# A change to a kernel

A Trainium2 kernel in Tile. Each change is traced through the code before it is run; then its result is given, and at the end why.

## The inputs

From the reference program:

~~~python
D_MODEL = 1024
BATCH = 1
SEQ = 256
DEPTH = 2
GRID_W = 64
CTX_LEN = 256
N_MIXERS = 3
N_MOD = 9
NORM_EPS = 1e-6
D_FF = 2816
FFT_GROUPS = 8
FFT_GROUP_W = D_MODEL // FFT_GROUPS
RET_HEADS = D_MODEL // 256
RET_DK = D_MODEL // RET_HEADS
RET_DV = 2 * RET_DK
RET_HK = RET_HEADS * RET_DK
RET_HV = RET_HEADS * RET_DV
RET_CHUNK = 128
ROPE_BASE = 10000.0
ROPE_FREQS = RET_DK // 4
S5_GROUP = 16
S5_GROUPS = D_MODEL // S5_GROUP
S5_STATE = 64
S5_DT_MIN = 0.001
S5_DT_MAX = 0.1
S5_C_STD = 0.5
N_FNET = (DEPTH + 2) // N_MIXERS
N_RET = (DEPTH + 1) // N_MIXERS
N_S5 = DEPTH // N_MIXERS
D_MIX = D_MODEL
SSD_INNER = D_MIX // 2
SSD_HEAD_DIM = 64
SSD_HEADS = SSD_INNER // SSD_HEAD_DIM
SSD_GROUPS = 2
SSD_STATE = 128
SSD_CONV = 4
SSD_CHUNK = 128
SSD_XBC = SSD_INNER + 2 * SSD_GROUPS * SSD_STATE
POOL_WIDTH = D_MIX // 4
POOL_GROUPS = 4
POOL_GROUP_DIM = POOL_WIDTH // POOL_GROUPS
ATTN_WIDTH = D_MIX - SSD_INNER - POOL_WIDTH
ATTN_HEAD_DIM = 64
ROPE_THETA = 500000.0
def setup_inputs(seed=0):
    out = dict(first_inputs(seed))
    for name, value in second_inputs(seed + 1).items():
        if name != "x":
            out[name + "_2"] = value
    return out
def setup_inputs(seed=0):
    import zlib
    import numpy as np
    out = dict(_drawn_inputs(seed))
    spreads = {}
    factors = {'norm_g': 3.113, 'conv_b_2': 4.713, 'd_skip_2': 2.803}
    for name, (base, spread) in spreads.items():
        noise = np.random.default_rng([zlib.crc32(name.encode()), seed]).standard_normal(out[name].shape)
        drawn = base * np.exp(spread * noise) if base else spread * noise
        out[name] = jnp.asarray(drawn.astype(out[name].dtype))
    for name, factor in factors.items():
        out[name] = (out[name] * factor).astype(out[name].dtype)
    return out
~~~

## The kernel

This version passes the check below. Parts that the changes do not touch are left out, as marked.

~~~python
import math
from contextlib import ExitStack, contextmanager
import numpy as np
import concourse.bass as bass
import concourse.tile as tile
from concourse import mybir
from concourse._compat import with_exitstack
F32 = mybir.dt.float32
F32R = mybir.dt.float32r
I32 = mybir.dt.int32
AF = mybir.ActivationFunctionType
OP = mybir.AluOpType
D = 1024
KC = 8
SEQ = 256
CTX = 256
DFF = 2816
# ... lines 18 to 24 stand in the diff
    n = np.arange(256)
    out = {}
    tri = (p[:, None] <= p[None, :]).astype(f32)
    msk = np.where(p[None, :] <= p[:, None], 0.0, -1e30).astype(f32)
# ... lines 29 to 58 left out
def tile_two_blocks(ctx: ExitStack, tc: tile.TileContext, a: dict, out: bass.AP, dbg=None):
    nc = tc.nc
    dbg = dbg or {}
    V, A, PE, GP = nc.vector, nc.scalar, nc.tensor, nc.gpsimd
    seq = [0]
    def tl(pool, shape, dt=F32, tag="t", bufs=None):
        seq[0] += 1
        kw = {} if bufs is None else {"bufs": bufs}
        return pool.tile(shape, dt, name=f"{tag}_{seq[0]}", tag=tag, **kw)
    cst = ctx.enter_context(tc.tile_pool(name="cst", bufs=1))
    res = ctx.enter_context(tc.tile_pool(name="res", bufs=1))
    wp = ctx.enter_context(tc.tile_pool(name="wp", bufs=3))
    sm = ctx.enter_context(tc.tile_pool(name="sm", bufs=2))
# ... lines 72 to 74 left out
    def ps(tag="ps"):
        return spare.pop(tag, None) or tl(pp, [128, 512], F32, tag, banks[tag])
    NOSYNC = mybir.DependencyInfo(mybir.DependencyClass.NoSync, mybir.DependencyReason.DATA)
    class Order:
        def __init__(self):
            self.last = None
        def __call__(self, i):
            i = i.ins
            if self.last is not None:
                tc.add_manual_dep(i, self.last.name, NOSYNC, reason="order")
            self.last = i
    @contextmanager
    def behind(*last):
        with ExitStack() as st:
            for o in last:
                o = o.last if isinstance(o, Order) else o
                if o is not None:
                    st.enter_context(tc.issue_after(o))
            yield
# ... lines 94 to 97 left out
    ident = tl(cst, [128, 128], F32, "ident")
    tri = tl(cst, [128, 4, 128], F32, "tri")
    TRI = tri[:, 0, :]
    MASK3 = tri[:, 1:4, :].rearrange("p a b -> p (a b)")
    invd = tl(cst, [128, 128], F32, "invd")
    inv512 = tl(cst, [128, 128], F32, "inv512")
    epsc = tl(cst, [128, 1], F32, "epsc")
# ... lines 105 to 110 stand in the diff
         ("ng", a["norm_g"].rearrange("l j (k p) -> (l j k) p", p=128))],
        [("bm1", a["b_mod"][1].rearrange("(k p) -> k p", p=128)),
         ("fg", a["final_norm_g"].rearrange("(k p) -> k p", p=128)),
         ("psc", a["pool_scale_2"].rearrange("l (k p) -> (l k) p", p=128)),
         ("sn", a["ssd_norm_2"].rearrange("l (k p) -> (l k) p", p=128)),
         ("cb", a["conv_b_2"].rearrange("l (k p) -> (l k) p", p=128))],
# ... lines 117 to 124 left out
        for nm, ap in plan[i]:
            eng.dma_start(t[at:at + ap.shape[0], :], ap)
            at += ap.shape[0]
    def vec_cols(i, t):
        base = sum(sum(ap.shape[0] for _, ap in part) for part in plan[:i])
        at = 0
        for nm, ap in plan[i]:
            cols[nm] = base + at
            at += ap.shape[0]
        p = ps()
        PE.transpose(p[:, :at], t[:at, :], ident[:at, :at])
        V.tensor_copy(VEC[:, base:base + at], p[:, :at])
# ... lines 137 to 174 stand in the diff
                PE.matmul(o, ll if i == 1 else lh, rl if i == 2 else rh, start=start and i == 0, stop=stop and i == 2)
    def mm3(o, l, r, start, stop):
        (lh, ll), (rh, rl) = l, r
        PE.matmul(o, lh, rh, start=start, stop=False)
        PE.matmul(o, ll, rh, start=False, stop=False)
        return PE.matmul(o, lh, rl, start=False, stop=stop)
# ... lines 181 to 185 left out
    def rsqrt_(y, ms, n=2):
# ... lines 187 to 190 left out
        for _ in range(3):
# ... lines 192 to 194 left out
        A.activation(y, p, AF.Sqrt, bias=epsc)
# ... lines 196 to 199 left out
        for _ in range(n):
            order(PE.matmul(o, ident, ident, start=True, stop=True))
    def bcast(y, p=None, order=lambda i: None):
        p = ps()[:, :256] if p is None else p
        for t in range(2):
            order(PE.transpose(p[:, t * 128:(t + 1) * 128], y[:, t:t + 1].to_broadcast([128, 128]), ident))
        rb = tl(sm, [128, 256], F32, "rb", 3)
        A.copy(rb, p)
# ... lines 208 to 215 stand in the diff
            self.order, self.squares = Order(), Order()
        def add(self, x):
            i, self.i = self.i, self.i + 1
            new = i in (0, self.cut, self.n - 1)
            if self.room:
                s = self.room[i]
            else:
                s = tl(sm, [128, 256], F32, "sqacc", 2) if i == 0 else tl(sm, [128, 256], F32, "tmp", 6)
            self.squares(A.activation(s, x, AF.Square))
            if new:
                self.sums.append(s)
            else:
                e = GP if self.i <= self.slow else V
                self.order(e.tensor_tensor(self.sums[-1], self.sums[-1], s, OP.add))
        def cols(self, p, inv=invd, root=False, order=lambda i: None):
            for j, x in enumerate(self.sums):
                for t in range(2):
                    order(PE.matmul(p[:, t:t + 1], x[:, t * 128:(t + 1) * 128], inv[:, 0:1],
                                    start=(j == 0 and t == 0), stop=(j == len(self.sums) - 1 and t == 1)))
            y = tl(sm, [128, 2], F32, "rstd")
            if root:
                rsqrt_root(y, p[:, :2])
                return y
            ms = tl(sm, [128, 2], F32, "ms")
            V.tensor_scalar(ms, p[:, :2], EPS, None, OP.add)
            rsqrt_(y, ms)
            return y
        def rstd(self, tag="ps", inv=invd, root=False, idle=(0, 0, 0)):
# ... lines 244 to 247 left out
            order, nxt = Order(), ps(tag)
# ... lines 249 to 251 left out
            rb = bcast(y, p[:, 256:512], order)
            busy(order, nxt[:, :128], idle[2])
            spare[tag] = nxt
            return y, rb
    def root_ready(x):
        A.activation(tl(sm, [128, 1], F32, "dummy", 1), x, AF.Sqrt, scale=0.0, bias=epsc)
    MODU = {}
# ... lines 259 to 282 stand in the diff
            A.copy(e, p[:, :256])
            for j in range(2):
                PE.transpose(p[:, 256 + j * 128:256 + (j + 1) * 128], e[:, j * 128:(j + 1) * 128], ident)
            r = tl(sm, [128, 2, 8], F32, "modr")
            V.tensor_reduce(r[:, :, :2 * n], p[:, 256:512].rearrange("p (j q s) -> p j s q", j=2, q=4)[:, :, 0:2 * n, :],
                            axis=mybir.AxisListType.X, op=OP.add)
            for i, (l, u) in enumerate(self.units):
                bm = vc(f"bm{l}", 2 * u, 2)
                t = MODU[l, u] = tl(cst, [128, 2, 2], F32, f"mod{l}_{u}")
                V.tensor_tensor(t, r[:, :, 2 * i:2 * i + 2], bm[:, :, None].to_broadcast([128, 2, 2]), OP.add)
                m, k = u // 4, u % 4 * 2
                if m % 3 == 1:
                    g = vc("ng", (l * 3 + m // 3) * 8 + k, 2)
                    V.scalar_tensor_tensor(t, t, 1.0, g[:, :, None].to_broadcast([128, 2, 2]), OP.add, OP.mult)
                elif m in (2, 8):
                    V.tensor_scalar(t, t, 0.5, None, OP.mult)
# ... lines 299 to 313 stand in the diff
    x1_cm = tc.tile_pool(name="x1", bufs=1)
# ... lines 315 to 321 stand in the diff
        for k0 in range(0, len(ks), 2):
            if s == 0 and k0 == 4:
                mid[:] = [ov.last, oa.last]
            two = ks[k0:k0 + 2]
            xn, xs = {}, {}
            for k in two:
                xn[k] = tl(sm, [128, 256], F32, "tmp", 6)
                ov(V.tensor_tensor(xn[k], h[k][:, b:e], rb, OP.mult))
# ... lines 330 to 340 stand in the diff
        nc.sync.dma_start(ident, a["eye"])
        vt = [tl(fp, [128, 4, 128], F32, f"g{NBLK - 1}"), tl(fp, [128, 128], F32, f"g{NBLK - 2}")]
# ... lines 343 to 346 left out
        GP.memset(invd, 1.0 / D)
        GP.memset(inv512, 1.0 / 512.0)
        xin = [tl(fp, [128, 2, 512], F32, f"g{NBLK - 3 - i}").rearrange("p a b -> p (a b)") for i in range(4)]
# ... lines 350 to 360 stand in the diff
        p = ps()
        PE.transpose(p[:, :16], cr[:16, :], ident[:16, :16])
        for s in range(2):
            A.activation(cT[:, :, 6 + s], p[:, 8 * s:8 * s + 8], AF.Silu)
        vec_cols(0, vt[0][:, 0, :])
        rbs = []
        for s in range(2):
            b, e = ST[s]
            ms = tl(sm, [128, 2], F32, "ms")
            for t in range(2):
                sq = tl(fp, [128, 2, 512], F32, f"g{NBLK - 7}").rearrange("p a b -> p (a b)")
# ... lines 372 to 376 left out
            for k in range(KC):
                p = ps()
                for t in range(2):
                    PE.transpose(p[:, t * 128:(t + 1) * 128], xin[2 * s + t][:, k * 128:(k + 1) * 128], ident)
                if k % 2:
                    A.copy(h[k][:, b:e], p[:, :256])
# ... lines 383 to 419 stand in the diff
                for s, (b, e) in enumerate(ST):
                    post(gb[:, :, b:e], pair[s][0], pair[s][1])
                continue
            if T == 256 or blk == 0:
                for s, (b, e) in enumerate(ST[:T // 256]):
                    pair = [ps("ps" if s else tag if blk == 0 else "acc").rearrange("p (m t) -> p m t", m=2) for _ in range(2)]
# ... lines 426 to 428 left out
                    else:
                        for w in range(2):
                            for m in range(2):
                                for k in range(KC):
                                    mm3(pair[w][:, m, :], ws[w](k, m * 128, (m + 1) * 128), X(k, b, e),
# ... lines 434 to 451 stand in the diff
        elif n == 2:
            banks_ = [[ps("acc") for _ in range(4)], [ps(), ps(), ps(), ps("one")]]
        else:
            banks_ = [[ps(), ps(), ps(), ps("one"), ps("acc")]]
        first, last = ((0, 2, 4, 6), (1, 3, 5, 7)) if n == 2 or four else ((0, 2, 4, 6, 7), (1, 3, 5, 6, 7))
        acc = [[b[4][:, :256] if d == 7 and len(b) == 5 else b[d // 2][:, d % 2 * 256:d % 2 * 256 + 256] for d in range(KC)]
               for b in banks_]
        order = list(order or range(npair))
        def part(i, s, d, ws, xs):
            b, e = ST[s]
            for j in range(2):
                end = mm3(acc[s][d], ws(j, d * 128, (d + 1) * 128), tuple(x[:, b:e] for x in xs[j]),
                          i == 0 and j == 0 and d in first, i == len(order) - 1 and j == 1 and d in last)
            return end
        for i, q in enumerate(order):
            raw = wrows(wsrc, q * 256)
# ... lines 468 to 481 stand in the diff
        def some(s, ds, stat=None, wide=None):
            b, e = sts[s]
            for d in ds:
                with behind(*[o for o in (stat, wide if d == 7 else None) if o]):
                    end = tail(s, d)
# ... lines 487 to 490 left out
        if len(sts) == 2:
            two = ((0, 1), (2, 3), (4, 5), (6, 7))
            for ds in two:
                some(0, ds)
            p, stat, wide = ps("acc"), Order(), Order()
# ... lines 496 to 501 stand in the diff
            idle(some(1, two[3], None, wide))
            spare["acc"] = nxt = ps("acc")
            busy(idle, nxt[:, :128], IDLE2)
# ... lines 505 to 510 left out
    def from_g(fp, g, T, bufs=4):
        def get(j):
            hi = tl(fp, [128, T], F32R, "ghi", bufs)
            lo = tl(fp, [128, T], F32R, "glo", bufs)
# ... lines 515 to 540 stand in the diff
            for s, (b, e) in enumerate(ST):
                for g in range(KC):
                    p = ps("acc")
                    for t in range(2):
                        mm3(p[:, t * 256:(t + 1) * 256], X(g, b + t * 128, b + (t + 1) * 128),
                            tabs(4), True, True)
                    hi, lo = tl(fp, [128, 512], F32R, "phi", 4), tl(fp, [128, 512], F32R, "plo", 4)
                    split_into(hi, lo, p)
                    p = ps()[:, :256]
                    for n in range(2):
                        for q in range(2):
# ... lines 552 to 559 stand in the diff
        z = tl(pool, [128, n], F32, "spz", 2)
        q = tl(pool, [128, n], F32, "spq", 2)
        V.tensor_scalar(e, x, -1.0, None, OP.mult)
        V.tensor_tensor(e, e, x, OP.min)
        A.activation(e, e, AF.Exp)
# ... lines 565 to 568 left out
        V.tensor_scalar(q, z, 2.0 / 17.0, 2.0 / 15.0, OP.mult, OP.add)
        for d in (13, 11, 9, 7, 5, 3, 1):
            V.tensor_tensor(q, q, z, OP.mult)
            V.tensor_scalar(q, q, 2.0 / d, None, OP.add)
# ... lines 573 to 580 stand in the diff
            nc.scalar.dma_start(rc, a["rc"])
            nc.scalar.dma_start(rs, a["rs"])
# ... lines 583 to 585 left out
            src = a["ret_decay_logit"]
# ... lines 587 to 596 left out
            for hd in range(4):
# ... lines 598 to 619 left out
                pq = [ps("acc")[:, :256] for _ in range(2)]
# ... lines 621 to 629 left out
                    p = ps("acc")
# ... lines 631 to 639 left out
                        p = ps("acc")
# ... lines 641 to 659 left out
                        p = ps("acc")
# ... lines 661 to 676 left out
                sq = Sq(4)
# ... lines 678 to 680 left out
                _, rb = sq.rstd(inv=inv512)
# ... lines 682 to 686 left out
    def h_stats():
        sq = Sq(KC, KC, room=ROOM)
# ... lines 689 to 691 left out
    def pre_high(g, k):
        return A.activation(XH[k][:, :256], h[k][:, :256], AF.Copy, scale=g[:, k:k + 1])
    def pre_low(g, k):
        return V.scalar_tensor_tensor(XL[k][:, :256], h[k][:, :256], g[:, k:k + 1], XH[k][:, :256].bitcast(F32),
                                      OP.mult, OP.subtract)
    def add_normed(fp, acc, name, l, f, nxt, tag="acc"):
        g = tl(sm, [128, 8], F32, "pg")
        V.tensor_scalar(g, vc(name, l * 8, 8), f, None, OP.mult)
        sq = Sq(KC, room=ROOM, cut=4)
        for d in range(KC):
            sq.add(acc[d])
        after[:] = [sq.squares]
        _, rb = sq.rstd(tag, root=True, idle=IDLE)
        ov, oa = Order(), Order()
        for d0 in range(0, KC, 2):
            t = [tl(sm, [128, 256], F32, "tmp", 6) for _ in range(2)]
            def normed(d):
# ... lines 709 to 729 stand in the diff
                u = tl(fp, [128, 2, 256], F32, "upr", 2)
                V.tensor_tensor(s, pa, rb2, OP.mult)
                A.activation(s, s, AF.Silu)
                V.tensor_tensor(u, pb, rb2, OP.mult)
                V.tensor_tensor(g, s, u, OP.mult)
            g = ffn_up(fp, 256, a[f"{nm}_w_gate_2"][l], 0, a[f"{nm}_w_up_2"][l], 0, post, tag=tag, slow=SLOW)
# ... lines 736 to 742 stand in the diff
            return bass.AP(tensor=src.tensor, offset=src.offset, ap=[[0, 128], [1, n]])
        for l in range(2):
            wdt = tl(pool, [128, KC, 8], F32, f"wdt{l}")
            GP.dma_start(wdt, a["w_in_2"][l][:, 1536:1544].rearrange("(k p) n -> p k n", p=128))
# ... lines 747 to 752 left out
            src = a["d_skip_2"][l]
# ... lines 754 to 764 left out
        for nm, n in (("cw", 64), ("cb", 16)):
# ... lines 766 to 768 left out
    def hybrid(l, nxt):
        y, rb, _ = h_stats()
        wi = a["w_in_2"][l]
        with tc.tile_pool(name=f"mix{l}", bufs=1) as fp:
            wdt, db, na, ds_, bd = SMALL[l]
            YH, YL = tl(fp, [128, KC, 256], F32R, "YH"), tl(fp, [128, KC, 256], F32R, "YL")
# ... lines 775 to 777 left out
            def feat(c0):
                raw = wcols(wi, c0)
# ... lines 780 to 783 left out
                    p = ps("acc")
# ... lines 785 to 788 left out
            def tok_weights(i):
                raw = wcols(wi, 1800 + 256 * i, extra=8 if i == 0 else 0)
# ... lines 791 to 803 left out
                    p = ps("acc")
# ... lines 805 to 824 left out
            pq = [ps("acc") for _ in range(2)]
# ... lines 826 to 914 left out
                po = ps("ps" if c else "one")
# ... lines 916 to 968 left out
                po = ps("one")
# ... lines 970 to 973 left out
            sq = Sq(4)
            for b in range(2):
                for c, p in enumerate(feat(b * 256)):
# ... lines 977 to 982 left out
                    sq.add(ys[:, j, :])
            root_ready(zs[:, 0:1])
            _, rs_ = sq.rstd(inv=inv512, root=True)
            for j in range(4):
                V.scalar_tensor_tensor(ys[:, j, :], ys[:, j, :], vc("sn", l * 4 + j), rs_, OP.mult, OP.mult)
# ... lines 988 to 1000 stand in the diff
    x1_cm.__exit__(None, None, None)
    x2 = ctx.enter_context(tc.tile_pool(name="x2", bufs=1))
    wpools[:] = [wp, wp, x2]
# ... lines 1004 to 1010 stand in the diff
        for k in (k0, k0 + 1):
            ov(V.scalar_tensor_tensor(h[k][:, :256], h[k][:, :256], vc("fg", k), rbs[0], OP.mult, OP.mult))
            oa(pre_high(vc("ff1_norm_pre_2", 0, 8), k))
        for k in (k0, k0 + 1):
            ov(pre_low(vc("ff1_norm_pre_2", 0, 8), k))
# ... lines 1016 to 1020 left out
    for l in range(2):
        swiglu(l, "ff1", vc("mix_norm_pre_2", l * 8, 8), (lambda: small_operands(x2)) if l == 0 else None)
        dump(f"h_1{l}", h)
        hybrid(l, vc("ff2_norm_pre_2", l * 8, 8))
# ... lines 1025 to 1042 stand in the diff
        'a_log_2', 'd_skip_2', 'ssd_norm_2', 'pool_w_2', 'pool_scale_2', 'w_out_2', 'mix_norm_post_2',
        'ff2_norm_pre_2', 'ff2_w_gate_2', 'ff2_w_up_2', 'ff2_w_down_2', 'ff2_norm_post_2']
def kernel(**inputs):
    import concourse.bacc as _bacc
    from concourse.bass_utils import run_bass_kernel_spmd as _run
# ... lines 1048 to 1060 left out
~~~

## The check

Each version is built for the chip and then run in the instruction-level simulator with its race detector on. The run must end, and the outputs must be finite and agree with the reference within bounds. A version can fail by a data race, a semaphore race, a deadlock, NaN or inf, wrong values, a read of memory that it has not written, or a refusal by the build. The simulator fills memory that was never written with NaN and refuses most reads of bytes that still belong to an earlier tile. Tile gives a tile its slot at its first write; tiles of one tag take their slots in the order in which the code first writes them, while other ready work may be reordered; a deadlock over slots is found when the kernel is built. The race detector takes semaphore waits and drains, with what follows from them, as order. Queue order serves between TensorE's matmuls and transposes, except in the row-tile case below; on another engine it does not order a compute instruction's write after an earlier compute instruction's read, whatever the distance. It also counts as data races, when nothing orders them, two engines on one PSUM bank and 32-partition quadrant, reads included; two matmuls from different row tiles of one tiling mode into one bank and quadrant; and two Pool instructions in which different Q7 cores both read or both write the same 16 partitions, the cores being counted from each operand's start partition. A wait on an engine's compute instruction covers its earlier compute instructions. Most reads of SBUF or PSUM bytes last written under another tensor's name are refused, padding included.

## Change 1, to the kernel above

~~~diff
--- before.py
+++ after.py
@@ -18,7 +18,6 @@
 NJ = DFF // 128
 NBLK = DFF // 256
 EPS = 1e-6
-WBUFS = 8
 def constants():
     f32 = np.float32
     p = np.arange(128)
@@ -105,6 +104,9 @@
     GP.memset(epsc, EPS)
     cT = tl(cst, [128, KC, 38], F32, "cT")
     GP.memset(cT, 0.0)
+    one = tl(cst, [128, 39], F32, "one")
+    GP.memset(one, 0.0)
+    GP.memset(one[:, 7:8], 1.0)
     cols = {}
     plan = [
         [("bm0", a["b_mod"][0].rearrange("(k p) -> k p", p=128)),
@@ -137,38 +139,60 @@
     def vc(name, i=0, n=1):
         o = cols[name] + i
         return VEC[:, o:o + n]
-    def wcols(src, c0, n=256, extra=0):
+    def wcols(src, c0, n=256, extra=0, load=True):
         raw = tl(wp, [128, KC, n + extra], F32, "raw", 3)
-        nc.sync.dma_start(raw[:, :, :n], src[:, c0:c0 + n].rearrange("(k p) n -> p k n", p=128))
+        if load:
+            nc.sync.dma_start(raw[:, :, :n], src[:, c0:c0 + n].rearrange("(k p) n -> p k n", p=128))
         return raw
     def wrows(src, r0):
         raw = tl(wp, [128, 2, D], F32, "raw", 3)
         nc.sync.dma_start(raw, src[r0:r0 + 256, :].rearrange("(j p) n -> p j n", p=128))
         return raw
     def split_into(hi, lo, x, e=V):
-        A.copy(hi, x)
-        e.tensor_tensor(lo, x, hi.bitcast(F32), OP.subtract)
+        return A.copy(hi, x), e.tensor_tensor(lo, x, hi.bitcast(F32), OP.subtract)
     wpools, wturn, gate, mid, after = [wp], [0], [], [], []
+    def parts(pool, shape, other=False):
+        n, c = (2 if other else 6) // (1 if pool is wp else 2), "abcd"[other]
+        return tl(pool, shape, F32R, f"whi{c}", n), tl(pool, shape, F32R, f"wlo{c}", n)
     class Split:
         def __init__(self, raw, some=range(4), early=(), late=(), slow=()):
             self.rows = raw.shape[1] == 2
             self.n = raw.shape[2]
-            self.t = {}
-            pool = wpools[wturn[0] % len(wpools)]
+            self.raw, self.t = raw, {}
+            self.pool = wpools[wturn[0] % len(wpools)]
             wturn[0] += 1
             for i in some:
-                shape = [128, 512] if self.rows else [128, 2, self.n]
-                x = raw[:, i // 2, i % 2 * 512:i % 2 * 512 + 512] if self.rows else raw[:, 2 * i:2 * i + 2, :]
-                n = WBUFS if pool is wp else 4
-                self.t[i] = tl(pool, shape, F32R, "whi", n), tl(pool, shape, F32R, "wlo", n)
                 with behind(*(late if i >= 2 else early)):
-                    split_into(*self.t[i], x, GP if i in slow else V)
+                    self.part(i, GP if i in slow else V)
+        def part(self, i, e=V):
+            shape = [128, 512] if self.rows else [128, 2, self.n]
+            x = self.raw[:, i // 2, i % 2 * 512:i % 2 * 512 + 512] if self.rows else self.raw[:, 2 * i:2 * i + 2, :]
+            self.t[i] = parts(self.pool, shape, i == 3)
+            split_into(*self.t[i], x, e)
         def __call__(self, k, a=0, b=None):
             b = self.n if b is None else b
             if self.rows:
                 i = 2 * k + a // 512
                 return tuple(t[:, a % 512:a % 512 + b - a] for t in self.t[i])
             return tuple(t[:, k % 2, a:b] for t in self.t[k // 2])
+    class Seven:
+        def __init__(self, raw, room=None):
+            self.t = {}
+            a11, a12, a21, a22 = (raw[:, k:k + 4, c:c + 128] for c in (0, 128) for k in (0, 4))
+            s1, s3, s2, s4 = room or (a22, a21, a11, a12)
+            self.part(1, a11)
+            self.part(4, a22, True)
+            GP.tensor_tensor(s1, a21, a22, OP.add)
+            self.part(2, a12)
+            GP.tensor_tensor(s3, a11, a21, OP.subtract)
+            GP.tensor_tensor(s2, s1, a11, OP.subtract)
+            self.last = [GP.tensor_tensor(s4, a12, s2, OP.subtract)]
+            for i, x in ((3, s4), (5, s1), (6, s2), (7, s3)):
+                ends = self.part(i, x)
+            self.last += ends
+        def part(self, i, x, other=False):
+            self.t[i] = parts(wp, [128, 4, 128], other)
+            return split_into(*self.t[i], x)
     def mm3s(items):
         for i in range(3):
             for o, (lh, ll), (rh, rl), start, stop in items:
@@ -208,8 +232,8 @@
         first[0] = p
         return rb
     first = [None]
-    IDLE = (1, 3, 6)
-    IDLE2 = 10
+    IDLE = (2, 4, 6)
+    IDLE2 = 8
     class Sq:
         def __init__(self, n, slow=0, room=None, cut=None):
             self.n, self.slow, self.room, self.cut, self.sums, self.i = n, slow, room, cut, [], 0
@@ -259,24 +283,32 @@
     def mod(l, m, k, s=None):
         t = MODU[l, m * 4 + k // 2]
         return t[:, k % 2, :] if s is None else t[:, k % 2, s:s + 1]
-    def mod_load(l, u, pool=None):
-        if pool is None:
-            return wcols(a["w_mod"][l], u * 256)
-        raw = tl(pool, [128, KC, 256], F32, "mraw", 2)
-        nc.sync.dma_start(raw, a["w_mod"][l][:, u * 256:(u + 1) * 256].rearrange("(k p) n -> p k n", p=128))
-        return raw
+    def mod_load(l, u, pool, tags=("mraw",) * 4, n=5):
+        kc = KC // len(tags)
+        src = a["w_mod"][l][:, u * 256:(u + 1) * 256].rearrange("(k p) n -> p k n", p=128)
+        ts = [tl(pool, [128, kc, 256], F32, tag, n) for tag in tags]
+        for i, t in enumerate(ts):
+            nc.sync.dma_start(t, src[:, i * kc:(i + 1) * kc, :])
+        return lambda k: ts[k // kc][:, k % kc, :]
     class Mods:
-        def __init__(self, n):
-            self.n, self.units, self.p = n, [], ps("one")
+        def __init__(self, n, tag="one"):
+            self.n, self.units, self.p = n, [], ps(tag)
         def add(self, l, u, raw):
             i = len(self.units)
             self.units.append((l, u))
             for k in range(KC):
                 g = k % 4
-                PE.matmul(self.p[32 * g:32 * g + 32, :256], cT[:, k, 6 - 2 * i:38 - 2 * i], raw[:, k, :],
+                PE.matmul(self.p[32 * g:32 * g + 32, :256], cT[:, k, 6 - 2 * i:38 - 2 * i], raw(k),
                           start=(i == 0 and k < 4), stop=(i == self.n - 1 and k >= 4))
             if i == self.n - 1:
                 self.finish()
+        def add_sums(self, l, u, accs):
+            i = len(self.units)
+            self.units.append((l, u))
+            for s, acc in enumerate(accs):
+                j = 2 * i + s
+                g = j % 4
+                PE.matmul(self.p[32 * g:32 * g + 32, :256], one[:, 7 - j:39 - j], acc, start=j < 4, stop=j >= 4)
         def finish(self):
             p, n = self.p, self.n
             e = tl(sm, [128, 256], F32, "tmp", 6)
@@ -299,15 +331,66 @@
     def pairs(l, *ms):
         return [(l, m * 4 + i) for i in range(4) for m in ms]
     queue = (pairs(0, 2) + pairs(0, 3, 4) + pairs(0, 5) + pairs(0, 6, 7) + pairs(0, 8)
-             + pairs(1, 0, 1) + pairs(1, 2) + pairs(1, 3, 4) + pairs(1, 5) + pairs(1, 6, 7) + pairs(1, 8))
-    qpos, batch = [0], [None]
-    def fill(pool, upto):
-        if qpos[0] < min(upto, len(queue)):
-            if qpos[0] % 4 == 0:
-                batch[0] = Mods(4)
-            un = queue[qpos[0]]
-            batch[0].add(*un, mod_load(*un, pool=pool))
+             + pairs(1, 0, 1) + pairs(1, 2) + pairs(1, 6, 7) + pairs(1, 3, 4) + pairs(1, 5) + pairs(1, 8))
+    qpos, batch, held, under = [0], [None], [], []
+    def sums(unit, pool, accs):
+        raw = mod_load(*unit, pool)
+        a0, a1 = accs
+        for k in range(0, KC, 2):
+            yield
+            for j in (k, k + 1):
+                if j:
+                    V.scalar_tensor_tensor(a0, raw(j), cT[:, j, 6:7], a0, OP.mult, OP.add)
+                else:
+                    V.tensor_scalar(a0, raw(j), cT[:, j, 6:7], None, OP.mult)
+            for j in (k, k + 1):
+                A.activation(raw(j), raw(j), AF.Copy, scale=cT[:, j, 7:8])
+            if k:
+                GP.tensor_tensor(a1, a1, raw(k), OP.add)
+                GP.tensor_tensor(a1, a1, raw(k + 1), OP.add)
+            else:
+                GP.tensor_tensor(a1, raw(0), raw(1), OP.add)
+    def filling(pool):
+        if qpos[0] % 4 == 0:
+            batch[0] = Mods(4)
+        un = queue[qpos[0]]
+        qpos[0] += 1
+        accs = [tl(pool, [128, 256], F32, f"macc{s}", 1) for s in range(2)]
+        yield from sums(un, pool, accs)
+        batch[0].add_sums(*un, accs)
+        if len(batch[0].units) == 4:
+            batch[0].finish()
+    def fill(pool, upto, steps=4):
+        while steps:
+            if not under:
+                if qpos[0] >= min(upto, len(queue)):
+                    return
+                under.append(filling(pool))
+                next(under[0])
+            if next(under[0], 0) == 0:
+                under.clear()
+            steps -= 1
+    def hold(pool, most=12, n=1):
+        for _ in range(n if held or n > 1 else 2):
+            if len(held) == most or qpos[0] == len(queue):
+                return
+            un, k = queue[qpos[0]], len(held)
+            x = tl(x1, [128, 512], F32, f"XL{k}") if k < KC else tl(pool, [128, 512], F32, "tx", 4)
+            accs = [x[:, :256], x[:, 256:]]
+            for _ in sums(un, pool, accs):
+                pass
+            held.append((un, accs))
             qpos[0] += 1
+    def release(n, tags):
+        ms = []
+        for i, (un, accs) in enumerate(held[:n]):
+            if i % 4 == 0:
+                ms.append(Mods(4, tags[i // 4]))
+            ms[-1].add_sums(*un, accs)
+            if n == KC:
+                XL[i] = tl(x1, [128, 512], F32R, f"XL{i}")
+        del held[:n]
+        return ms
     h = [tl(res, [128, 512], F32, f"h{k}") for k in range(KC)]
     ST = ((0, 256), (256, 512))
     ROOM = [h[k][:, 256:512] for k in range(KC)]
@@ -315,7 +398,7 @@
     x1 = x1_cm.__enter__()
     XH = [tl(x1, [128, 512], F32R, f"XH{k}") for k in range(KC)]
     XL = [tl(x1, [128, 512], F32R, f"XL{k}") for k in range(KC)]
-    def modnorm(l, j, s, rb, ks=range(KC)):
+    def modnorm(l, j, s, rb, ks=range(KC), keep=None, aside=()):
         b, e = ST[s]
         ks = list(ks)
         ov, oa = Order(), Order()
@@ -330,11 +413,22 @@
             for k in two:
                 G, S = mod(l, 3 * j + 1, k, s), mod(l, 3 * j, k, s)
                 oa(A.activation(XH[k][:, b:e], xn[k], AF.Identity, scale=G, bias=S))
-                xs[k] = tl(sm, [128, 256], F32, "tmp", 6)
+                xs[k] = keep[k // 2][:, s, k % 2, :] if keep else tl(sm, [128, 256], F32, "tmp", 6)
                 ov(V.tensor_scalar(xs[k], xn[k], G, S, OP.mult, OP.add))
             for k in two:
-                ov(V.tensor_tensor(XL[k][:, b:e], xs[k], XH[k][:, b:e].bitcast(F32), OP.subtract))
+                if k in aside:
+                    GP.tensor_tensor(XL[k][:, b:e], xs[k], XH[k][:, b:e].bitcast(F32), OP.subtract)
+                else:
+                    ov(V.tensor_tensor(XL[k][:, b:e], xs[k], XH[k][:, b:e].bitcast(F32), OP.subtract))
         gate[:] = [ov, oa]
+    def modnorms(l, j, rbs, keep=None):
+        ms = []
+        for s, rb in enumerate(rbs or ()):
+            if s:
+                ms = release(len(held), ("one", "ps"))
+            modnorm(l, j, s, rb, keep=keep, aside=(range(3, KC), range(KC))[s] if j == 1 else ())
+        for m in ms:
+            m.finish()
     def X(k, b, e):
         return XH[k][:, b:e], XL[k][:, b:e]
     def head(fp):
@@ -350,11 +444,25 @@
         def load_x(s):
             for t in range(2):
                 nc.sync.dma_start(xin[2 * s + t], a["x" if s == 0 else "ctx"][0, t * 128:(t + 1) * 128, :])
+        units = pairs(0, 0, 1)
+        wi = a["ffn_w_in"][0, 0]
+        w0 = [wcols(None, 0, load=False) for _ in range(2)]
+        def load_w(i):
+            for w, c in zip(w0, (0, DFF)):
+                nc.sync.dma_start(w[:, 4 * i:4 * i + 4, :],
+                                  wi[512 * i:512 * i + 512, c:c + 256].rearrange("(k p) n -> p k n", p=128))
+        where = [(fp,), (fp, ("g0", "g1"), None), (fp, ("g2", "g3"), None), (wp, ("raw",), 3),
+                 (fp,), (fp, ("g7", "g8"), None), (fp, ("g0", "g1"), None), (fp, ("g2", "g3"), None)]
+        raws = []
+        def load_m(i):
+            for n in (2 * i, 2 * i + 1):
+                raws.append(mod_load(*units[n], *where[n]))
         load_x(0)
-        units = pairs(0, 0, 1)
-        raws = [mod_load(*un, pool=fp) for un in units[:2]]
-        w0 = [wcols(a["ffn_w_in"][0, 0], c) for c in (0, DFF)]
+        load_m(0)
+        load_w(0)
         load_x(1)
+        load_m(1)
+        load_w(1)
         for i in range(1, 4):
             vec_rows(i, GP, vt[0][:, i, :])
         GP.dma_start(tri, a["tri"])
@@ -383,37 +491,118 @@
                 else:
                     V.tensor_copy(h[k][:, b:e], p[:, :256])
         def lead(i):
+            keep[i] = kept(fp, i)
+            if i >= 2:
+                load_m(i)
             m = Mods(2)
-            for n, un in enumerate(units[2 * i:2 * i + 2]):
-                m.add(*un, raws[n] if i == 0 else mod_load(*un, pool=None if (2 * i + n) % 3 == 2 else fp))
+            for n in (2 * i, 2 * i + 1):
+                m.add(*units[n], raws[n])
             for s in range(2):
-                modnorm(0, 0, s, rbs[s], (2 * i, 2 * i + 1))
+                modnorm(0, 0, s, rbs[s], (2 * i, 2 * i + 1), keep)
             if i == 3:
                 for i in range(1, 4):
                     vec_cols(i, vt[0][:, i, :])
-        return w0, lead
-    def ffn_up(fp, T, wa, ca, wb, cb, post, mods=0, start=None, tag="acc", slow=()):
+        keep = {}
+        return w0, lead, keep
+    def kept(fp, i):
+        return tl(fp, [128, 2, 2, 256], F32, f"g{(4, 5, 6, 9)[i]}")
+    def right_factors(fp, keep):
+        r = {1: lambda k: X(k, 0, 256), 2: lambda k: X(k + 4, 0, 256), 3: lambda k: X(k + 4, 256, 512)}
+        ts = {i: [] for i in (4, 5, 6, 7)}
+        for i in range(2):
+            (b11, b12), (b21, b22) = ((keep[i + q][:, 0], keep[i + q][:, 1]) for q in (0, 2))
+            GP.tensor_tensor(b11, b12, b11, OP.subtract)
+            GP.tensor_tensor(b12, b22, b12, OP.subtract)
+            GP.tensor_tensor(b22, b22, b11, OP.subtract)
+            GP.tensor_tensor(b21, b21, b22, OP.subtract)
+            for j, x in ((5, b11), (6, b22), (7, b12)):
+                if j == 7:
+                    hl = [tl(fp, [128, 512], F32R, "tx", 4) for _ in range(2)]
+                else:
+                    hl = [tl(fp, [128, 512], F32R, tag, 4) for tag in ("ghi", "glo")]
+                hl = [y.rearrange("p (k t) -> p k t", k=2) for y in hl]
+                split_into(*hl, x)
+                ts[j].append(hl)
+            for k in range(2):
+                split_into(*X(2 * i + k, 256, 512), b21[:, k])
+        r[4] = lambda k: X(k, 256, 512)
+        for j in (5, 6, 7):
+            r[j] = lambda k, j=j: tuple(y[:, k % 2, :] for y in ts[j][k // 2])
+        return r
+    def ffn_up(fp, T, wa, ca, wb, cb, post, mods=0, steps=4, start=None, tag="acc", slow=(), keep=None):
         g = []
+        def product(o, i, ws, start, stop):
+            for k in range(4):
+                mm3(o, tuple(x[:, k, :] for x in ws.t[i]), right[i](k), start and k == 0, stop and k == 3)
+        def plus(o, u, p, g, mul):
+            V.tensor_tensor(o, u, p, OP.add)
+            if mul:
+                V.tensor_tensor(g, g, o, OP.mult)
+        def seven(gb, ws, mul):
+            g11, g12, g21, g22 = (gb[:, m, t:t + 256] for m in range(2) for t in (0, 256))
+            p15, p26 = ([o[:, :256], o[:, 256:]] for o in (ps("acc"), ps("acc")))
+            p37, p4 = ([o[:, :256], o[:, 256:]] for o in (ps(), ps()))
+            for i, p in enumerate((p15, p26, p37)):
+                product(p[0], i + 1, ws, True, False)
+            for i, p in enumerate((p15, p26, p37)):
+                product(p[1], i + 5, ws, False, True)
+            product(p4[0], 4, ws, True, True)
+            u, v, w = (tl(sm, [128, 256], F32, "tmp", 6) for _ in range(3))
+            A.copy(u, p15[0])
+            V.tensor_tensor(v, u, p26[1], OP.add)
+            plus(u if mul else g11, u, p26[0], g11, mul)
+            V.tensor_tensor(w, v, p15[1], OP.add)
+            x = tl(sm, [128, 256], F32, "tmp", 6) if mul else g12
+            plus(x, w, p37[0], g12, mul)
+            plus(w if mul else g22, w, p37[1], g22, mul)
+            V.tensor_tensor(v, v, p37[1], OP.add)
+            plus(v if mul else g21, v, p4[0], g21, mul)
+            if not mul:
+                for m in range(2):
+                    A.activation(gb[:, m, :], gb[:, m, :], AF.Silu)
         def joint(pair, ws, k, b, e):
             mm3s([(pair[w][:, m, :], ws[w](k, m * 128, (m + 1) * 128), X(k, b, e),
                    m == 0 and k == 0, m == 1 and k == KC - 1) for w in range(2) for m in range(2)])
         for blk in range(NBLK):
             ws = []
+            if T == 512 and blk:
+                gb = tl(fp, [128, 2, T], F32, f"g{blk}")
+                g.append(gb)
+                for w, (src, c0) in enumerate(((wa, ca), (wb, cb))):
+                    raw, room = wcols(src, c0 + blk * 256), None
+                    if blk == 1 and w == 0:
+                        room = [x[:, j] for x in (tl(fp, [128, 2, 4, 128], F32, f"g{i}") for i in (7, 8)) for j in range(2)]
+                    with behind(*(gate if blk == 1 else ())):
+                        s7 = Seven(raw, room)
+                        if room:
+                            right = right_factors(fp, start[2] if start else keep)
+                    if blk > 1 or w:
+                        with behind(*[i.ins for i in s7.last]):
+                            fill(fp, mods, steps)
+                    seven(gb, s7, w)
+                continue
             for w, (src, c0) in enumerate(((wa, ca), (wb, cb))):
-                raw = start[0][w] if start and blk == 0 else wcols(src, c0 + blk * 256)
+                if start and blk == 0:
+                    ws.append(Split(start[0][w], (0,)))
+                    continue
+                raw = wcols(src, c0 + blk * 256)
                 if T == 256 and blk == 1 and w == 0:
                     ws.append(Split(raw, early=after, late=gate, slow=slow))
                 else:
                     with behind(*(gate if blk in (1, 2) else ())):
                         ws.append(Split(raw, late=mid if blk == 0 and w == 1 else (), slow=slow if blk < 2 else ()))
-                if not start or blk:
-                    fill(fp, mods)
+            if blk:
+                fill(fp, mods)
             gb = tl(fp, [128, 2, T], F32, f"g{blk}")
             g.append(gb)
             if start and blk == 0:
                 pair = [[ps("acc").rearrange("p (m t) -> p m t", m=2) for _ in range(2)] for _ in range(2)]
                 for i in range(4):
                     start[1](i)
+                    if i < 3:
+                        with behind(*gate):
+                            for w in ws:
+                                w.part(i + 1)
                     for s, (b, e) in enumerate(ST):
                         for k in (2 * i, 2 * i + 1):
                             joint(pair[s], ws, k, b, e)
@@ -434,18 +623,8 @@
                                         k == 0, k == KC - 1)
                     post(gb[:, :, b:e], pair[0], pair[1])
                 continue
-            acc = [[ps("acc"), ps("acc")], [ps(), ps()]]
-            for w in range(2):
-                for m in range(2):
-                    for k in range(KC):
-                        mm3(acc[w][m], ws[w](k, m * 128, (m + 1) * 128), X(k, 0, T),
-                            k == 0, k == KC - 1)
-            for m in range(2):
-                post(gb[:, m, :], acc[0][m], acc[1][m])
-        while qpos[0] < min(mods, len(queue)):
-            fill(fp, mods)
         return g
-    def rows_product(T, wsrc, npair, get, order=None, tail=False, four=False, slow=()):
+    def rows_product(T, wsrc, npair, get, order=None, tail=False, four=False, slow=(), more=None):
         n = T // 256
         if four:
             banks_ = [[ps("acc") for _ in range(4)]]
@@ -468,14 +647,16 @@
             with behind(*gate):
                 ws = Split(raw, slow=slow)
             xs = [get(2 * q + j) for j in range(2)]
+            if more:
+                more()
             if tail and i == len(order) - 1:
                 return acc, lambda s, d: part(i, s, d, ws, xs)
-            for d in range(KC):
-                for s in range(n):
-                    part(i, s, d, ws, xs)
+            for s, d in [(s, d) for s in range(n) for d in range(KC)] if i == 0 else \
+                    [(s, d) for d in range(KC) for s in range(n)]:
+                part(i, s, d, ws, xs)
         return acc
-    def rows_gated(T, wsrc, npair, get, l, m):
-        acc, tail = rows_product(T, wsrc, npair, get, tail=True)
+    def rows_gated(T, wsrc, npair, get, l, m, more=None, early=0):
+        acc, tail = rows_product(T, wsrc, npair, get, tail=True, more=more)
         sts = ST[:T // 256]
         sq = [Sq(KC, 4, cut=4) for _ in sts] if len(sts) == 2 else [Sq(KC, 4, room=ROOM, cut=4)]
         out = []
@@ -496,6 +677,8 @@
             some(1, two[0])
             y = sq[0].cols(p, root=True, order=stat)
             some(1, two[1])
+            for r in release(early, ("acc", "acc")):
+                r.finish()
             some(1, two[2], stat)
             out.append(bcast(y, p[:, 256:512], wide))
             idle = Order()
@@ -515,26 +698,24 @@
             split_into(hi, lo, g(j))
             return hi, lo
         return get
-    def ffn_half(l, i, rbs, T, mods=0):
-        for s, rb in enumerate(rbs or ()):
-            modnorm(l, 2 * i, s, rb)
+    def ffn_half(l, i, rbs, T, mods=0, steps=4):
         w_in, w_out = a["ffn_w_in"][l, i], a["ffn_w_out"][l, i]
         with tc.tile_pool(name=f"ffn{l}{i}", bufs=1) as fp:
             def post(g, pa, pb):
-                s = tl(fp, [128, 512], F32, "sil", 2)
-                s = s.rearrange("p (m t) -> p m t", m=2) if len(pa.shape) == 3 else s
-                A.activation(s, pa, AF.Silu)
-                V.tensor_tensor(g, s, pb, OP.mult)
-            g = ffn_up(fp, T, w_in, 0, w_in, DFF, post, mods, None if rbs else head(fp))
+                A.activation(g, pa, AF.Silu)
+                V.tensor_tensor(g, g, pb, OP.mult)
+            keep = [kept(fp, i) for i in range(4)] if rbs and T == 512 else None
+            modnorms(l, 2 * i, rbs, keep)
+            g = ffn_up(fp, T, w_in, 0, w_in, DFF, post, mods, steps, None if rbs else head(fp), keep=keep)
             root_ready(g[-1][:, 1, 0:1])
-            return rows_gated(T, w_out, NJ // 2, from_g(fp, lambda j: g[j // 2][:, j % 2, :], T, 4 if T == 512 else 6), l, 6 * i + 2)
+            return rows_gated(T, w_out, NJ // 2, from_g(fp, lambda j: g[j // 2][:, j % 2, :], T, 4 if T == 512 else 6), l, 6 * i + 2,
+                              (lambda: hold(fp)) if T == 512 else None, 8 if T == 512 else 0)
     def fourier(rbs):
         tab = tl(wp, [128, KC, 256], F32, "raw", 3)
         nc.sync.dma_start(tab[:, 0:4, :], a["fn"].rearrange("p n q f -> p (n q) f"))
         nc.sync.dma_start(tab[:, 4:6, :], a["fc"])
         tabs = Split(tab, (2, 0, 1))
-        for s, rb in enumerate(rbs):
-            modnorm(0, 1, s, rb)
+        modnorms(0, 1, rbs)
         with tc.tile_pool(name="fou", bufs=1) as fp:
             YH = [tl(fp, [128, 512], F32R, f"YH{g}") for g in range(KC)]
             YL = [tl(fp, [128, 512], F32R, f"YL{g}") for g in range(KC)]
@@ -552,8 +733,11 @@
                             c = n * 256 + q * 128
                             mm3(p, (hi[:, c:c + 128], lo[:, c:c + 128]), tabs(2 * n + q),
                                 n == 0 and q == 0, n == 1 and q == 1)
-                    split_into(YH[g][:, b:e], YL[g][:, b:e], p)
-            return rows_gated(512, a["fnet_w_out"][0], KC // 2, lambda j: (YH[j], YL[j]), 0, 5)
+                    ends = split_into(YH[g][:, b:e], YL[g][:, b:e], p)
+            def more():
+                with behind(*[i.ins for i in ends]):
+                    hold(fp, 8, 2)
+            return rows_gated(512, a["fnet_w_out"][0], KC // 2, lambda j: (YH[j], YL[j]), 0, 5, more, 8)
     def softplus(pool, o, x, n):
         e = tl(pool, [128, n], F32, "spe", 2)
         s = tl(pool, [128, n], F32, "sps", 2)
@@ -573,8 +757,7 @@
         V.tensor_tensor(q, q, s, OP.mult)
         V.scalar_tensor_tensor(o, x, 0.0, q, OP.max, OP.add)
     def retention(rbs):
-        for s, rb in enumerate(rbs):
-            modnorm(1, 1, s, rb)
+        modnorms(1, 1, rbs)
         wi = a["ret_w_in"][0]
         with tc.tile_pool(name="ret", bufs=1) as fp:
             rc, rs = tl(fp, [128, 2, 256], F32, "rc"), tl(fp, [128, 2, 256], F32, "rs")
@@ -709,21 +892,55 @@
                 ov(V.scalar_tensor_tensor(t[d - d0], acc[d], g[:, d:d + 1], rb, OP.mult, OP.mult))
             def added(d):
                 ov(V.tensor_tensor(h[d][:, :256], h[d][:, :256], t[d - d0], OP.add))
-                if nxt is not None:
-                    oa(pre_high(nxt, d))
+                oa(pre_high(nxt, d))
             for step, d in ((normed, d0), (normed, d0 + 1), (added, d0), (added, d0 + 1)) if d0 else \
                     ((normed, 0), (added, 0), (normed, 1), (added, 1)):
                 step(d)
-            if nxt is not None:
-                for d in (d0, d0 + 1):
-                    ov(pre_low(nxt, d))
+            for d in (d0, d0 + 1):
+                ov(pre_low(nxt, d))
         gate[:] = [ov, oa]
+    def turned(fp):
+        r = [tl(fp, [128, D], F32, f"hT{t}") for t in range(2)]
+        for t in range(2):
+            for q in range(2):
+                p = ps("one")
+                for k in range(4):
+                    PE.transpose(p[:, k * 128:(k + 1) * 128], h[q * 4 + k][:, t * 128:(t + 1) * 128], ident)
+                A.copy(r[t][:, q * 512:(q + 1) * 512], p)
+        return r
+    def last_add(fp, acc, name, l, f, hT):
+        g = tl(sm, [128, 8], F32, "pg")
+        V.tensor_scalar(g, vc(name, l * 8, 8), f, None, OP.mult)
+        sq = Sq(KC, room=ROOM, cut=4)
+        p = ps("acc")
+        accT = [[ps("acc") for _ in range(2)], [ps() for _ in range(2)]]
+        def turn(d):
+            u = tl(fp, [128, 256], F32, "u", KC)
+            A.activation(u, acc[d], AF.Copy, scale=g[:, d:d + 1])
+            for t in range(2):
+                PE.transpose(accT[d // 4][t][:, d % 4 * 128:(d % 4 + 1) * 128], u[:, t * 128:(t + 1) * 128], ident)
+        for d in range(KC):
+            sq.add(acc[d])
+            if d < 5:
+                turn(d)
+        order = Order()
+        y = sq.cols(p, root=True, order=order)
+        with behind(sq.squares, order):
+            for d in range(5, KC):
+                turn(d)
+        for q in range(2):
+            for t in range(2):
+                o = tl(fp, [128, 512], F32, "out", 4)
+                V.scalar_tensor_tensor(o, accT[q][t], y[:, t:t + 1], hT[t][:, q * 512:(q + 1) * 512], OP.mult, OP.add)
+                nc.sync.dma_start(out[0, t * 128:(t + 1) * 128, q * 512:(q + 1) * 512], o)
     def swiglu(l, nm, nxt, then=None, tag="acc"):
         _, rb, order = h_stats()
         if then:
             with behind(order):
                 then()
         with tc.tile_pool(name=f"{nm}{l}", bufs=1) as fp:
+            if nxt is None:
+                hT = turned(fp)
             rb2 = rb[:, None, :].to_broadcast([128, 2, 256])
             def post(g, pa, pb):
                 s = tl(fp, [128, 2, 256], F32, "sil", 2)
@@ -736,7 +953,10 @@
             root_ready(g[-1][:, 1, 0:1])
             mid[:] = []
             acc, = rows_product(256, a[f"{nm}_w_down_2"][l], NJ // 2, from_g(fp, lambda j: g[j // 2][:, j % 2, :], 256, 6))
-            add_normed(fp, acc, f"{nm}_norm_post_2", l, 0.5, nxt)
+            if nxt is None:
+                last_add(fp, acc, f"{nm}_norm_post_2", l, 0.5, hT)
+            else:
+                add_normed(fp, acc, f"{nm}_norm_post_2", l, 0.5, nxt)
     SMALL = []
     def small_operands(pool):
         def bc128(src, n):
@@ -988,13 +1208,13 @@
                 split_into(YH[:, j, :], YL[:, j, :], ys[:, j, :], V if j < 2 else GP)
             acc, = rows_product(256, a["w_out_2"][l], 4, lambda j: (YH[:, j, :], YL[:, j, :]), order=(2, 3, 0, 1), four=True, slow=SLOW)
             add_normed(fp, acc, "mix_norm_post_2", l, 1.0, nxt, "ps")
-    rbs = ffn_half(0, 0, None, 512, 24)
+    rbs = ffn_half(0, 0, None, 512, 4, 1)
     dump("h_a", h)
     rbs = fourier(rbs)
     dump("h_b", h)
-    rbs = ffn_half(0, 1, rbs, 512, 44)
+    rbs = ffn_half(0, 1, rbs, 512, 28, 1)
     dump("h_c", h)
-    rbs = ffn_half(1, 0, rbs, 512, 64)
+    rbs = ffn_half(1, 0, rbs, 512, 48, 2)
     dump("h_d", h)
     rbs = retention(rbs)
     dump("h_e", h)
@@ -1004,7 +1224,7 @@
     wturn[0] = 0
     XH = [tl(x2, [128, 256], F32R, f"XH{k}") for k in range(KC)]
     XL = [tl(x2, [128, 256], F32R, f"XL{k}") for k in range(KC)]
-    rbs = ffn_half(1, 1, rbs, 256)
+    rbs = ffn_half(1, 1, rbs, 256, 64)
     dump("h_f", h)
     ov, oa = Order(), Order()
     for k0 in range(0, KC, 2):
@@ -1025,18 +1245,6 @@
         dump(f"h_2{l}", h)
         swiglu(l, "ff2", vc("ff1_norm_pre_2", 8, 8) if l == 0 else None, tag="ps")
         dump(f"h_3{l}", h)
-    op = ctx.enter_context(tc.tile_pool(name="op", bufs=1))
-    for q in range(4):
-        for t in range(2):
-            p = ps("acc")
-            for k in range(2):
-                PE.transpose(p[:, k * 128:(k + 1) * 128], h[q * 2 + k][:, t * 128:(t + 1) * 128], ident)
-            o = tl(op, [128, 256], F32, "out", 4)
-            if t:
-                A.copy(o, p[:, :256])
-            else:
-                V.tensor_copy(o, p[:, :256])
-            nc.sync.dma_start(out[0, t * 128:(t + 1) * 128, q * 256:(q + 1) * 256], o)
 _INS = ['x', 'c', 'ctx', 'c_ctx', 'w_mod', 'b_mod', 'norm_g', 'ffn_w_in', 'ffn_w_out', 'fnet_w_out', 'ret_w_in',
         'ret_w_out', 'ret_decay_logit', 'final_norm_g', 'ff1_norm_pre_2', 'ff1_w_gate_2', 'ff1_w_up_2',
         'ff1_w_down_2', 'ff1_norm_post_2', 'mix_norm_pre_2', 'w_in_2', 'conv_w_2', 'conv_b_2', 'dt_bias_2',
~~~

### Trace

1. Hunks in order.
- `WBUFS` goes and `one` [128,39] arrives in `cst`.
- `wcols` gains `load`. `split_into` returns its two instructions. Split parts use tags `whia`/`whib` and `wloa`/`wlob` (6 and 2 in `wp`, 3 and 1 elsewhere). `Seven` is new.
- `IDLE` and `IDLE2` change.
- `mod_load` splits into tiles by tag. `Mods` gains `tag` and `add_sums`.
- `queue` is reordered. `sums`, `filling`, `hold` and `release` are new and `fill` is rewritten, using `mraw`, `macc`, `XL{k}` and `tx`.
- `modnorm` gains `keep` and `aside`; `modnorms` is new.
- `head` loads in another order.
- `right_factors` and `seven` are new. `rows_product` and `rows_gated` gain `more` and `early`.
- Phase heads change, and `turned` and `last_add` are new. The tail output block goes.

2. Algebra of `Seven`. `raw[:, k:k + 4, c:c + 128]` makes a11=(k0,c0), a12=(k4,c0), a21=(k0,c128), a22=(k4,c128). The sums are s1=a21+a22, s3=a11-a21, s2=s1-a11, s4=a12-s2. The right side has T1=b12-b11, T3=b22-b12, T2=b22-T1 and b21-T2, which is minus T4. `r[3]` is B22 and `r[4]` is the negated T4.
In `seven`, C11=P1+P2, v=P1+P6, w=v+P5, C12=w+P3, C22=w+P7, and C21=v+P7+p4. With the sign inside p4 these are Winograd's formulas. `g12` is m=0, t=256, as required.

3. Are operands overwritten too early? Without `room`, s1 goes into a22 after `self.part(4, a22, True)`, s3 into a21 after s1 read it, s2 into a11 after part 1 and s3, and s4 into a12 after part 2. Each read stands earlier in the code, and Tile orders the overwrite. `split_into(*X(2 * i + k, 256, 512), ...)` replaces B12, whose only reader is block 0.

4. Slots of the split tags. One Seven first writes `whia` in the order 1, 2, 3, 5, 6, 7, and the products run 1, 2, 3, 5, 6, 7, then 4. Six slots fit and drain in that order; part 4 sits in `whib` with two. Block 0 has two Splits: 3+3 of `a` and 1+1 of `b`. `tabs` takes three of `a`, leaving three for the first row Split. No slot waits on later code.

5. PSUM bits. In `p15`, P1 has start at k=0, which clears the whole bank in all quadrants. P5 goes to the other 256 columns with start False, so its first matmul finds clear bits and overwrites, and later ones add. The Trainium skill's PSUM page gives exactly this idiom for groups on disjoint columns. P4 has its own bank. Each vector add has one PSUM input, so the operands are legal.

6. `add_sums`. `one[:, 7-j:39-j]` puts the 1.0 at output row j; j=0 reads 7:39 and j=7 reads 0:32, both inside 39 columns. Group g=j%4 is started for j<4 and added to by j+4. The other rows get zeros, and the reduction over q sees row j once. `e` reads all 128 partitions, all written.

7. Does `sums` match its count? `mod_load` defaults to four tags, so kc=2 and each tile is 2 KiB; five `mraw` slots are 10 KiB. The generator yields before k=0, 2, 4, 6, so priming plus four steps makes one unit, and `None == 0` is false in between.
- ffn00: 19 calls of one step finish units 0 to 3.
- ffn01: units 24 to 27, likewise.
- ffn10: 38 steps against 32 for units 40 to 47.
- ffn11: one unit per block, 60 to 63.

Every batch begins at a multiple of four.

8. Are the modulations ready? After ffn00, `hold` takes 2+10=12 units, 4 to 15. `release(8)` gives (0,3) and (0,4) before Fourier's norm, and the last four give (0,5). Fourier holds 16 to 23, its (0,6,7). ffn01 holds 28 to 39: (1,0,1) and (1,2). ffn10 fills (1,6,7) and holds 48 to 59: (1,3,4) and (1,5). All 64 are placed before use.

9. Space in `ffn`. Taken away: 16 KiB of old `mraw` and 4 KiB of `sil`. Added: 10 KiB `mraw`, 8 KiB `tx`, 2 KiB `macc`. At T=512 the pool stays level, and `wp` keeps 8 slots per half.

10. `XL{k}` handover. `hold` writes F32 tiles under tag `XL{k}` after the last X read; `release` rebinds `XL[i]` to a new F32R tile, first written in the next `modnorm`. Both halves of the held tile are wholly written, a0 by `V.tensor_scalar` and a1 by `GP.tensor_tensor(a1, raw(0), raw(1), OP.add)`. Reads come only under that name.

11. The four `tx` tiles. Held indices 8 to 11 come from `fp`, yet `release(len(held), ("one", "ps"))` runs in the next phase, after `with tc.tile_pool(name=f"ffn{l}{i}")` has ended. Is the read refused or overwritten? In ffn10 the new pool's `keep` tiles are written for s=0 in front of this read.
A tile's release depends on all accessors, and scheduling happens when the whole context exits, so the late matmul counts as an accessor. A new tile over those bytes can wait for it. The matmul needs only `one`, the sums and a bank, none produced by the s=0 norm, so no cycle appears. Whether the builder forbids access after a pool closes is not printed. This stays open as a risk.

12. Head tags.
- g0,g1: unit 1, unit 6, then gb (g0 in block 0, g1 in block 1).
- g2,g3: units 2 and 7.
- g7,g8: x tiles, unit 5, `room`, gb.
- g4: `sq`, then keep 0; g5, g6, g9 go from inputs to keep 1 to 3.
- `raw`: both w0 tiles, then unit 3.

Under the g tags each first write follows the previous tile's last use in code; the three `raw` tiles have a slot each. `w.part(i + 1)` comes one lead ahead of its product, and `load_w(1)` supplies rows for parts 2 and 3.

13. `rows_gated` banks. All four `acc` banks of s=0 are used up by `some(0, ds)`. Then p, two Mods and `nxt` make four. Lines 487 to 490 are left out, so the last reader there is not seen; the passing version's reuse of two banks fits this reading without proving it.

14. `last_add`. `acc` holds d=7's bank, p and two of `accT[0]`: four. `accT[1]` first needs a `ps` bank at `turn(4)`, by which time d=0 to 3 are squared and turned, freeing two. Each u is scaled by a per-feature g, transposed, then multiplied by the per-token `y[:, t:t + 1]` and added to `hT`. The output slice q*512 matches d//4. `h` is not written after `turned`.

15. `behind(*[i.ins for i in s7.last])` passes raw instructions, as `Order.last` also holds. `self.last += ends` extends a list with a tuple, which Python permits.

16. Weighing. No printed line gives a certain fault. The riskiest new access is the late read of the `tx` sums after their pool closes; what supports it is that each tile's release depends on all its accessors. A smaller doubt is rounding in the seven products, which stay in split precision with fp32 sums. The forecast is a pass, with the closed-pool read as the main way it could fail.

Verdict before the run: it passes the check (chance of passing: 66 in 100).

### Result

The version passed the check.

## Why change 1 passed

A near version was refused by the build:

~~~text
AssertionError: matmul output partition dimension mismatch: expected 0 (lhsT free dimension), but got 32
  line 733, in fourier: fill(fp, 28)
  line 370, in fill: if next(under[0], 0) == 0:
  line 360, in filling: batch[0].add_sums(*un, accs)
  line 311, in add_sums: PE.matmul(self.p[32 * g:32 * g + 32, :256], one[:, 7 - j:39 - j], acc, start=j < 4, stop=j >= 4)
~~~

From that version to this one (the hunks that bear on the fault; 9 others are left out):

~~~diff
--- before.py
+++ after.py
@@ -371,23 +371,24 @@
                 under.clear()
             steps -= 1
-    def hold(pool, most=12):
-        if len(held) < most and qpos[0] < len(queue):
+    def hold(pool, most=12, n=1):
+        for _ in range(n if held or n > 1 else 2):
+            if len(held) == most or qpos[0] == len(queue):
+                return
             un, k = queue[qpos[0]], len(held)
-            if k < KC:
-                accs = [x.bitcast(F32) for x in X(k, 256, 512)]
-            else:
-                x = tl(pool, [128, 512], F32, "tx", 4)
-                accs = [x[:, :256], x[:, 256:]]
+            x = tl(x1, [128, 512], F32, f"XL{k}") if k < KC else tl(pool, [128, 512], F32, "tx", 4)
+            accs = [x[:, :256], x[:, 256:]]
             for _ in sums(un, pool, accs):
                 pass
             held.append((un, accs))
             qpos[0] += 1
-    def release():
+    def release(n, tags):
         ms = []
-        for i, (un, accs) in enumerate(held):
+        for i, (un, accs) in enumerate(held[:n]):
             if i % 4 == 0:
-                ms.append(Mods(4, "ps" if i else "one"))
+                ms.append(Mods(4, tags[i // 4]))
             ms[-1].add_sums(*un, accs)
-        held.clear()
+            if n == KC:
+                XL[i] = tl(x1, [128, 512], F32R, f"XL{i}")
+        del held[:n]
         return ms
     h = [tl(res, [128, 512], F32, f"h{k}") for k in range(KC)]
@@ -526,6 +530,5 @@
             r[j] = lambda k, j=j: tuple(y[:, k % 2, :] for y in ts[j][k // 2])
         return r
-    STEPS = 3
-    def ffn_up(fp, T, wa, ca, wb, cb, post, mods=0, start=None, tag="acc", slow=(), keep=None):
+    def ffn_up(fp, T, wa, ca, wb, cb, post, mods=0, steps=4, start=None, tag="acc", slow=(), keep=None):
         g = []
         def product(o, i, ws, start, stop):
@@ -574,7 +577,7 @@
                         if room:
                             right = right_factors(fp, start[2] if start else keep)
-                    if blk > 1:
+                    if blk > 1 or w:
                         with behind(*[i.ins for i in s7.last]):
-                            fill(fp, mods, STEPS)
+                            fill(fp, mods, steps)
                     seven(gb, s7, w)
                 continue
@@ -729,8 +734,9 @@
                             mm3(p, (hi[:, c:c + 128], lo[:, c:c + 128]), tabs(2 * n + q),
                                 n == 0 and q == 0, n == 1 and q == 1)
-                    split_into(YH[g][:, b:e], YL[g][:, b:e], p)
-                    if g % 2:
-                        fill(fp, 28)
-            return rows_gated(512, a["fnet_w_out"][0], KC // 2, lambda j: (YH[j], YL[j]), 0, 5)
+                    ends = split_into(YH[g][:, b:e], YL[g][:, b:e], p)
+            def more():
+                with behind(*[i.ins for i in ends]):
+                    hold(fp, 8, 2)
+            return rows_gated(512, a["fnet_w_out"][0], KC // 2, lambda j: (YH[j], YL[j]), 0, 5, more, 8)
     def softplus(pool, o, x, n):
         e = tl(pool, [128, n], F32, "spe", 2)
@@ -1203,11 +1209,11 @@
             acc, = rows_product(256, a["w_out_2"][l], 4, lambda j: (YH[:, j, :], YL[:, j, :]), order=(2, 3, 0, 1), four=True, slow=SLOW)
             add_normed(fp, acc, "mix_norm_post_2", l, 1.0, nxt, "ps")
-    rbs = ffn_half(0, 0, None, 512, 12)
+    rbs = ffn_half(0, 0, None, 512, 4, 1)
     dump("h_a", h)
     rbs = fourier(rbs)
     dump("h_b", h)
-    rbs = ffn_half(0, 1, rbs, 512, 28)
+    rbs = ffn_half(0, 1, rbs, 512, 28, 1)
     dump("h_c", h)
-    rbs = ffn_half(1, 0, rbs, 512, 40)
+    rbs = ffn_half(1, 0, rbs, 512, 48, 2)
     dump("h_d", h)
     rbs = retention(rbs)
~~~

The likeliest place to break is batch alignment. `filling` opens a new `Mods(4)` only when `qpos[0] % 4 == 0`, and `one[:, 7 - j:39 - j]` is valid only up to j=7, which means four units. `hold` advances the same `qpos`, so the holds must leave `qpos` at a multiple of four before the next fill.

Here `for _ in range(n if held or n > 1 else 2):` takes two units on the first of the 11 calls, so 2+10=12 are held. `hold(fp, 8, 2)` takes 8 in Fourier's four calls. Filling therefore starts at 0, 24, 40 and 60.

In the near version `hold` took one unit per call. `ffn_half(0, 0, None, 512, 12)` needs 48 steps and its 18 calls of `STEPS = 3` give 54, so `qpos` reached 12; eleven holds made it 23. Fourier's `fill(fp, 28)` then found 23 % 4 = 3 and kept the finished batch. `add_sums` got i=4, j=8, and the slice -1:31 is empty. That is the message's "expected 0 (lhsT free dimension), but got 32".

The rule comes from the code's slice; the message confirms it. What the chip does with this version is not run.

The trace in hindsight. Steps 6 to 8 decided it: the slice bound at j=7, "Every batch begins at a multiple of four", and "2+10=12 units". Recounted: 19 calls against 16 steps, 38 against 32, and starts at 0, 24, 40 and 60 all hold. Step 14 has a false sentence, without effect on the verdict: it says that `h` is not written after `turned`, but `Sq(KC, room=ROOM, cut=4)` in `last_add` writes its squares into `h[k][:, 256:512]`; `turned` reads only the first 256 columns, so nothing is lost. Step 11 left open whether the `tx` sums may be read after their pool closes; the result settles that the build and simulator accept it. Step 13 rested on left-out lines for the `acc` banks; the run found no fault there. Step 16 ranked the closed-pool read above batch alignment, the place where the near version broke.

To carry over. When two consumers advance one queue counter and a batch opens only on a multiple of its size, count what each consumer takes per phase and confirm every start is aligned, because a fifth unit here made a slice start negative and empty.
